# A change to a kernel

A Trainium2 kernel in raw Bass. Each change is traced through the code before it is run; then its result is given, and at the end why.

## The inputs

From the reference program:

~~~python
D_MODEL = 1024
BATCH = 1
SEQ = 512
DEPTH = 2
MEM_LEN = 256
D_FF = 2816
FFN_RES = 0.5
EPS = 1e-6
MIX_W = D_MODEL
CONV_W = D_MODEL // 4
CONV_LEN = 3
HG_HEAD_DIM = 64
HG_W = 3 * D_MODEL // 8
HG_HEADS = HG_W // HG_HEAD_DIM
HG_EXP_CLIP = 80.0
RW_HEAD_DIM = 64
RW_W = MIX_W - CONV_W - HG_W
RW_HEADS = RW_W // RW_HEAD_DIM
RW_DECAY_RANK = 64
RW_A_RANK = 64
RW_G_RANK = 128
RW_PROJ = 3 * RW_W + RW_DECAY_RANK + RW_A_RANK + RW_G_RANK
RW_SPLITS = (RW_W, 2 * RW_W, 3 * RW_W, 3 * RW_W + RW_DECAY_RANK, 3 * RW_W + RW_DECAY_RANK + RW_A_RANK)
RW_DECAY_SCALE = 0.606531
RW_GN_EPS = 64e-5
CONV_PROJ = 3 * CONV_W
HG_PROJ = 4 * HG_W
IN_W = CONV_PROJ + HG_PROJ + RW_PROJ
CHUNK = 64
XA_HEADS = 4
XA_HEAD_DIM = D_MODEL // XA_HEADS
DEPTH_2 = 1
A_HEADS = 4
A_QK_DIM = 64
A_V_DIM = 2 * A_QK_DIM
B_HEADS = 4
B_HEAD_DIM = 64
DILATED_PATTERNS = ((128, 1), (512, 4), (2048, 16))
DILATED_BLK = 128
C_HEADS = 4
C_HEAD_DIM = 64
IDX_HEADS = 8
IDX_DIM = 64
TOPK_MAX = 256
def setup_inputs(seed=0):
    out = dict(first_inputs(seed))
    for name, value in second_inputs(seed + 1).items():
        if name != "x":
            out[name + "_2"] = value
    return out
def setup_inputs(seed=0):
    import zlib
    import numpy as np
    out = dict(_drawn_inputs(seed))
    spreads = {}
    factors = {'conv_b': 3.071,
     'hgrn_lb_logits': 6.726,
     'hgrn_norm': 4.168,
     'rwkv_k_k': 6.96,
     'rwkv_ln_w': 4.694,
     'xattn_norm': 8.0,
     'mem_norm': 7.561,
     'ffn2_norm': 3.686,
     'lam_q1_2': 5.905,
     'lam_k1_2': 5.002,
     'norm_mem_2': 5.256,
     'norm_memkv_2': 3.691,
     'conv_b_2': 11.724,
     'lam_q2_2': 3.824,
     'lam_k2_2': 3.001}
    for name, (base, spread) in spreads.items():
        noise = np.random.default_rng([zlib.crc32(name.encode()), seed]).standard_normal(out[name].shape)
        drawn = base * np.exp(spread * noise) if base else spread * noise
        out[name] = jnp.asarray(drawn.astype(out[name].dtype))
    for name, factor in factors.items():
        out[name] = (out[name] * factor).astype(out[name].dtype)
    return out
~~~

## The kernel

This version passes the check below. Parts that the changes do not touch are left out, as marked.

~~~python
from contextlib import ExitStack, contextmanager
import math
import numpy as np
import concourse.bass as bass
from concourse import mybir
F32 = mybir.dt.float32
F32R = mybir.dt.float32r
I32 = mybir.dt.int32
ALU = mybir.AluOpType
ACT = mybir.ActivationFunctionType
AX = mybir.AxisListType
P = 128
D = 1024
S = 512
# ... lines 15 to 26 left out
RING = 5
# ... lines 28 to 50 left out
for _name, _n in (("ident", 128), ("ones", 128), ("pair", 128), ("eye", 64), ("lev", 64 * len(LEVELS)),
                  ("odd", 64), ("low", 32 * (len(LEVELS) - 1)), ("before", 64), ("upto", 64), ("runs", 512),
# ... lines 53 to 56 left out
def constants():
# ... lines 58 to 61 left out
    put("ident", np.eye(P))
# ... lines 63 to 73 left out
    put("runs", (np.arange(S) % C != 0)[None, :])
# ... lines 75 to 106 left out
class Core:
    def __init__(self, nc, held):
        self.nc = nc
        at = (nc.sbuf_base + 31) // 32 * 32
# ... lines 111 to 156 left out
        self.ps = held.enter_context(nc.psum_tensor("ps", [P, 8, 512], F32))
        self.loaded = [held.enter_context(nc.semaphore(f"loaded{j}")) for j in range(RING)]
        self.n_loaded = [0] * RING
        self.rows = nc.dram_tensor("bias_rows", (HEADS, REACH), F32, kind="Internal").ap()
# ... lines 161 to 163 left out
    def c(self, name):
        return self.const[:, CONST[name][0]:CONST[name][0] + CONST[name][1]]
    def v1(self, name, k):
        at = self.layer * NV1 + VEC1[name][0] + k
# ... lines 168 to 172 left out
    def load_block(self, sp, j, block):
        rows, row, width = block
        sp.dma_start(self.ring[j][:, 0:width], rows[row]).then_inc(self.loaded[j], 16)
        self.n_loaded[j] += 16
        return self.n_loaded[j]
def blocks(rows, row0, width, n):
    return [(rows, row0 + i, width) for i in range(n)]
def rms_norm(core, src, gain, n_tok=S, dst=None, parts=None):
# ... lines 181 to 216 left out
class Stream:
    def __init__(self, core, halved, parted, used):
        self.core, self.halved, self.parted, self.used = core, halved, parted, used
# ... lines 220 to 225 left out
        core, total = self.core, len(self.plan)
# ... lines 227 to 233 left out
        core.ahead = []
# ... lines 235 to 237 left out
    def split_hi(self, act, n):
        if n >= len(self.plan):
            return
        core, j, width = self.core, n % RING, self.plan[n][2]
        act.wait_ge(core.loaded[j], self.values[n])
        act.activation(core.w_hi[j][:, 0:width], core.ring[j][:, 0:width], ACT.Copy).then_inc(self.halved, 1)
    def split_lo(self, dve, n):
        if n >= len(self.plan):
            return
        core, j, width = self.core, n % RING, self.plan[n][2]
        dve.wait_ge(self.halved, n + 1)
        dve.tensor_tensor(core.w_lo[j][:, 0:width], core.ring[j][:, 0:width], core.w_hi[j][:, 0:width].bitcast(F32),
                          ALU.subtract).then_inc(self.parted, 1)
    def multiply(self, pe, n, k_tiles, x, out, ready=None, aside=None):
        core, j = self.core, n % RING
# ... lines 253 to 282 left out
        self.core, self.sems = core, dict(zip(names, sems))
# ... lines 284 to 299 left out
        ph, core = self.phase, self.phase.core
# ... lines 301 to 305 left out
        ph, core = self.phase, self.phase.core
# ... lines 307 to 316 left out
        ph, core = self.phase, self.phase.core
# ... lines 318 to 320 left out
        ph, core = self.phase, self.phase.core
# ... lines 322 to 324 left out
        ph, core = self.phase, self.phase.core
# ... lines 326 to 330 left out
class TwoNorms(Norm):
# ... lines 332 to 338 left out
        ph, core = self.phase, self.phase.core
# ... lines 340 to 343 left out
        ph, core = self.phase, self.phase.core
# ... lines 345 to 353 left out
        ph, core = self.phase, self.phase.core
        pe.wait_ge(ph["gathered2"], KD)
        pe.matmul(core.ps[:, 6, :], core.c("ones"), core.total2, start=True, stop=True).then_inc(ph["summed2"], 1)
    def tensor_columns(self, pe):
        ph, core = self.phase, self.phase.core
        pe.wait_ge(ph["known"], self.no + 1)
        for q in range(4):
            last = pe.matmul(core.ps[:, 7, q:q + 1], core.root[:, q * P:(q + 1) * P], core.c("ident")[:, 0:1], start=True,
# ... lines 362 to 364 left out
        ph, core = self.phase, self.phase.core
# ... lines 366 to 368 left out
        ph, core = self.phase, self.phase.core
        act.wait_ge(ph["step"], 2)
        act.activation(core.total2, core.total2, ACT.Sqrt, bias=core.eps(),
                       scale=1.0 / D).then_inc(ph["rooted2"], 1)
# ... lines 373 to 377 left out
        ph, core = self.phase, self.phase.core
# ... lines 379 to 386 left out
        ph, core = self.phase, self.phase.core
# ... lines 388 to 393 left out
        core = self.phase.core
# ... lines 395 to 409 left out
class Part:
    def __init__(self, phase, its_blocks, banks, norm=None):
        self.phase, self.core, self.blocks, self.banks, self.norm = phase, phase.core, its_blocks, banks, norm
        self.n = len(its_blocks)
        phase.stream.add(self)
    def bank(self, i):
# ... lines 416 to 437 left out
class Gated(Part):
# ... lines 439 to 445 left out
    def tensor_all(self, pe):
        ph = self.phase
        for i in range(self.n):
# ... lines 449 to 451 left out
            ph.stream.multiply(pe, self.first + i, KD, tiles_of(self.x), self.core.ps[:, self.bank(i), :], ready)
# ... lines 453 to 467 left out
    def vector(self, dve, i):
        ph, core, p = self.phase, self.core, self.base + i // 2
        self.done(dve, i)
        ps = core.ps[:, self.bank(i), :]
# ... lines 472 to 483 left out
class ConvGated(Part):
# ... lines 485 to 498 left out
    def tensor_all(self, pe):
        ph = self.phase
        for i in range(self.n):
# ... lines 502 to 504 left out
            ph.stream.multiply(pe, self.first + i, KD, tiles_of(self.x), self.core.ps[:, self.bank(i), :], ready)
# ... lines 506 to 541 left out
        ph, core, k = self.phase, self.core, p - self.base // 2
# ... lines 543 to 545 left out
    def vector(self, dve, i):
        ph, core, n = self.phase, self.core, self.base + i
# ... lines 548 to 550 left out
        dve.tensor_tensor(self.raw[:, n % 4, 2:S + 2], core.ps[:, self.bank(i), :], core.root[:, :],
# ... lines 552 to 563 left out
class Onto(Part):
# ... lines 565 to 568 left out
    def tensor_all(self, pe, aside=None, within=None):
        ph = self.phase
        for i in range(self.n):
# ... lines 572 to 576 left out
            ph.stream.multiply(pe, self.first + i, self.k_tiles, self.x, self.core.ps[:, self.bank(i), :], ready,
# ... lines 578 to 584 left out
    def vector(self, dve, i):
        ph, core = self.phase, self.core
        self.done(dve, i)
        h = core.resid[:, i, :]
        dve.scalar_tensor_tensor(h, core.ps[:, self.bank(i), :], self.scale, h, ALU.mult, ALU.add).then_inc(ph["added"], 1)
# ... lines 590 to 594 left out
class Project(Part):
# ... lines 596 to 600 left out
    def tensor_all(self, pe, aside=None):
        ph, ring = self.phase, len(self.banks)
        for i in range(self.n):
# ... lines 604 to 608 left out
            ph.stream.multiply(pe, self.first + i, KD, self.x, self.core.ps[:, self.bank(i), 0:self.n_tok], ready)
# ... lines 610 to 612 left out
    def scalar(self, act, i):
        if self.norm is None:
            self.done(act, i)
            act.activation(self.dst(i), self.core.ps[:, self.bank(i), 0:self.n_tok], ACT.Copy).then_inc(self.phase["copied"], 1)
    def vector(self, dve, i):
        if self.norm is not None:
            self.done(dve, i)
            dve.tensor_tensor(self.dst(i), self.core.ps[:, self.bank(i), :], self.core.root[:, :],
# ... lines 621 to 628 left out
        ph, core = self.phase, self.core
# ... lines 630 to 659 left out
class MixIn(Project):
    def __init__(self, phase, io, layer, norm, first_banks):
        core = phase.core
# ... lines 663 to 680 left out
    def tensor_all(self, pe):
        ph, core = self.phase, self.core
        for i in range(self.n):
# ... lines 684 to 694 left out
            ph.stream.multiply(pe, self.first + i, KD, self.x, core.ps[:, self.bank(i), :], ready)
# ... lines 696 to 705 left out
        ph, core = self.phase, self.core
# ... lines 707 to 764 left out
    def vector_aside(self, dve, i, link):
        ph, core, p = self.phase, self.core, self.core.big
# ... lines 767 to 792 left out
        if i in (6, 7):
            for m in range(1) if i == 6 else range(1, 3):
                dve.tensor_tensor_scan(three(self.b)[:, m], core.c("runs"), three(self.t2)[:, m], 0.0, ALU.mult,
# ... lines 796 to 830 left out
class Select:
# ... lines 832 to 836 left out
        core = phase.core
        self.phase, self.core = phase, core
# ... lines 839 to 857 left out
        at = (i - self.SCORES) * self.PER_BLOCK
        return range(at, at + self.PER_BLOCK) if 0 <= at < self.n_parts else ()
    def tensor(self, pe, i):
        ph, core, ps = self.phase, self.core, self.core.ps
        if i == self.WEIGHTS:
            pe.wait_ge(ph["projected"], self.n_projected + 6)
            pe.wait_ge(ph["step"], 1)
            for q in range(QT):
                last = pe.matmul(ps[:, 6, 8 * q:8 * q + 8], self.weights[:, q * P:(q + 1) * P], core.c("ident")[:, 0:8],
# ... lines 867 to 877 left out
    def scalar(self, act, i):
        ph, ps = self.phase, self.core.ps
        for n in self.now(i):
            width = (self.of(n)[0] + 1) * P
# ... lines 882 to 884 left out
            act.activation(self.part[:, n % 2, 0:width], ps[:, 4 + n % 4, 0:width], ACT.Relu,
                           scale=64 ** -0.5).then_inc(ph["clipped"], 1)
    def vector(self, dve, i):
        ph, core, n_rounds = self.phase, self.core, TOPK // 8
# ... lines 889 to 893 left out
        for n in self.now(i):
            k, h = self.of(n)
            width = (k + 1) * P
            dve.wait_ge(ph["clipped"], n + 1)
            weight = core.small[:, 72 + 8 * k + h:73 + 8 * k + h]
            part, work = self.part[:, n % 2, 0:width], self.work[:, k - 1, 0:width]
# ... lines 900 to 960 left out
        self.phase, self.core, self.dram, self.gain = phase, phase.core, dram, gain
# ... lines 962 to 1006 left out
class Attend:
    def __init__(self, phase, q, mk, mv, parts, n_projected, n_copied):
        self.phase, self.core, self.q, self.mk, self.mv, self.parts = phase, phase.core, q, mk, mv, parts
# ... lines 1010 to 1020 left out
        ph, ps = self.phase, self.core.ps
# ... lines 1022 to 1032 left out
    def turn(self, pe, h, k):
        ph, ps = self.phase, self.core.ps
# ... lines 1035 to 1037 left out
        for i in range(4):
            last = pe.transpose(ps[:, self.turned_bank(h, k), i * P:(i + 1) * P], self.prob[:, h % 2, i, k * P:(k + 1) * P],
                                self.core.c("ident"))
        last.then_inc(ph["turned"], 1)
    def gather(self, pe, h, d):
        ph, ps = self.phase, self.core.ps
# ... lines 1044 to 1080 left out
        ph, ps = self.phase, self.core.ps
# ... lines 1082 to 1121 left out
        ph, ps = self.phase, self.core.ps
# ... lines 1123 to 1168 left out
        self.phase, self.core = phase, phase.core
# ... lines 1170 to 1188 left out
        core = phase.core
# ... lines 1190 to 1192 left out
        at = phase.given["hidden"]
# ... lines 1194 to 1212 left out
        core, big = phase.core, phase.core.big
        self.phase, self.core = phase, core
# ... lines 1215 to 1239 left out
        self.o.tensor_all(pe, within=lambda k: self.attend.tensor_within(pe, k))
    def scalar_all(self, act):
        st = self.phase.stream
        self.mixed.scalar_all(act)
        self.memory.scalar_squares(act)
        for i in range(KD):
            self.out.scalar(act, i)
            st.split_hi(act, self.out.first + i + LEAD)
            if i == 2:
                self.memory.scalar_root(act)
            if i == 3:
                self.memory.scalar_upper(act)
        self.keys.scalar_all(act)
        self.values.scalar_all(act)
        self.norm.scalar_root(act)
        for i in range(KD):
            st.split_hi(act, self.query.first + i + LEAD)
            self.attend.scalar_beside(act, i)
        self.attend.scalar_rest(act)
        self.o.scalar_all(act)
    def vector_all(self, dve):
        st = self.phase.stream
        self.mixed.vector_all(dve)
        self.memory.vector_joins(dve)
        for i in range(KD):
            self.out.vector(dve, i)
            st.split_lo(dve, self.out.first + i + LEAD)
            if i == 2:
                self.memory.vector_root(dve)
            if i == 4:
                self.memory.vector_lower(dve)
        self.keys.vector_all(dve)
        self.values.vector_all(dve)
        self.norm.vector_root(dve)
        for i in range(KD):
            self.attend.vector_before(dve, i)
            self.query.vector(dve, i)
            st.split_lo(dve, self.query.first + i + LEAD)
            self.attend.vector_beside(dve, i)
        self.attend.vector_rest(dve)
        self.o.vector_all(dve)
def tokens_of(a):
    return lambda m, q: a[:, m, q * P:(q + 1) * P]
def to_token_major(core, moves):
    ps = core.ps
    n_moves = len(moves)
    with stage(core.nc, "turned", "copied_a", "copied_v") as (block, turned, copied_a, copied_v):
        @block.tensor
        def _(pe):
            for n, (src, _) in enumerate(moves):
                for q in range(4):
                    if n >= 2:
                        pe.wait_ge(copied_v if n % 2 else copied_a, 4 * (n // 2 - 1) + q + 1)
                    for m in range(3):
                        last = pe.transpose(ps[:, 4 * (n % 2) + q, m * P:(m + 1) * P], src(m, q),
                                            core.c("ident"))
                    last.then_inc(turned, 1)
        @block.scalar
        def _(act):
            for n in range(0, n_moves, 2):
                for q in range(4):
                    act.wait_ge(turned, 4 * n + q + 1)
                    act.activation(moves[n][1][:, q, :], ps[:, q, 0:384], ACT.Copy).then_inc(copied_a, 1)
        @block.vector
        def _(dve):
            for n in range(1, n_moves, 2):
                for q in range(4):
                    dve.wait_ge(turned, 4 * n + q + 1)
                    dve.tensor_copy(moves[n][1][:, q, :], ps[:, 4 + q, 0:384]).then_inc(copied_v, 1)
def half(h):
    return slice(C * h, C * h + C)
CORNERS = ((0, 0), (1, 1), (0, 1), (1, 0))
SYSTEMS = [(m, h, 2 * q + r) for m in range(3) for q in range(NCH // 2) for h, r in CORNERS]
def by_head(ps, base, m, h, c, n=1):
# ... lines 1314 to 1319 stand in the diff
    three = lambda a: a.rearrange("p (m t) -> p m t", m=3)
    q, k, v, g = (big[:, n:n + 3, :] for n in (HQ, HF, HI, HG))
    b, ke, qe = u[0], u[3], u[4]
    v_n, ke_n = (u[n].rearrange("p (q f) -> p q f", q=4) for n in (6, 7))
    att = u[8]
    dec = core.small[:, 32:56]
    to_token_major(core, [(tokens_of(v), v_n), (tokens_of(three(ke)), ke_n)])
    gap = [u[1], u[2], u[3]]
    with stage(nc, "step", "gapped", "grown", "formed", "scored", "picked", "moved", "lora_g") as (
            block, step, gapped, grown, formed, scored, picked, moved, lora_g):
        @block.sync
        def _(sp):
            sp.dma_start(core.scr[:, 5, 512:512 + 384], g2[layer]).then_inc(lora_g, 16)
            sp.wait_ge(lora_g, 16)
        @block.vector
        def _(dve):
            link = chain(dve, step)
            link(dve.memset(att, 0.0))
            def differences(n):
                size = LEVELS[n]
                cut = lambda a: a.rearrange("p (n s t) -> p n s t", s=2, t=size)
                ref = cut(b)[:, :, 0, size - 1:size].to_broadcast([P, U3 // 2 // size, size])
                if n >= 3:
                    dve.wait_ge(scored, n - 1)
                dve.tensor_tensor(cut(gap[n % 3])[:, :, 1], cut(b)[:, :, 1], ref, ALU.subtract).then_inc(gapped, 1)
                dve.tensor_tensor(cut(gap[n % 3])[:, :, 0], ref, cut(b)[:, :, 0], ALU.subtract).then_inc(gapped, 1)
            def form(n):
                cut = lambda a: a.rearrange("p (n s t) -> p n s t", s=2, t=LEVELS[n])
                dve.wait_ge(grown, n + 1)
                for side, x in ((1, q), (0, k)):
                    dve.tensor_tensor(cut(gap[n % 3])[:, :, side], cut(gap[n % 3])[:, :, side],
                                      cut(flat(x))[:, :, side], ALU.mult).then_inc(formed, 1)
            def pick(n):
                mask = core.c("eye") if n == 0 else core.c("lev")[:, (n - 1) * C:n * C]
                dve.wait_ge(scored, n + 1)
                if n:
                    dve.wait_ge(picked, 4 * n)
                size = LEVELS[n - 1] if n else C
                later = lambda a: (a.rearrange("p (k s t) -> p k s t", s=2, t=size)[:, :, 1] if n else
                                   a.rearrange("p (k t) -> p k t", t=C))
                mask = later(mask).bitcast(I32)
                for half_banks in range(4):
                    bank = 4 * (n % 2) + half_banks
                    to = later(att[:, half_banks * 384:(half_banks + 1) * 384])
                    dve.copy_predicated(to.rearrange("p (n k) t -> p n k t", n=6),
                                        mask.unsqueeze(1).to_broadcast([P, 6, *mask.shape[1:]]),
                                        later(ps[:, bank, 0:384]).rearrange("p (n k) t -> p n k t", n=6)).then_inc(picked, 1)
            differences(0)
            for n in range(len(LEVELS)):
                if n + 1 < len(LEVELS):
                    differences(n + 1)
                form(n)
                pick(n)
            pick(len(LEVELS))
            dve.wait_ge(picked, 4 * (len(LEVELS) + 1))
        @block.scalar
        def _(act):
            act.activation(core.y[:, 0:2, :], big[:, 0:2, :], ACT.Copy).then_inc(moved, 1)
            for n in range(len(LEVELS)):
                act.wait_ge(gapped, 2 * (n + 1))
                act.activation(gap[n % 3], gap[n % 3], ACT.Exp).then_inc(grown, 1)
        @block.tensor
# ... lines 1382 to 1387 stand in the diff
                for m, h, c in SYSTEMS:
                    cols = slice(c * C, (c + 1) * C)
                    src = three(gap[(n - 1) % 3])[half(h), m, cols]
                    last = pe.matmul(by_head(ps, 4 * (n % 2), m, h, c), k[half(h), m, cols] if n == 0 else src,
                                     q[half(h), m, cols] if n == 0 else src, start=True, stop=True)
                last.then_inc(scored, 1)
    o = three(u[2])
    kv = u[3].rearrange("p (c f) -> p c f", c=NCH)
    state = core.spare[:, 0:9 * 192].rearrange("p (c f) -> p c f", c=9)
    sq, roots = three(u[0]), core.small[:, 64:88]
    with stage(nc, "inside", "added", "taken", "copied", "step", "carried", "crossed", "summed_v", "squared", "meant",
               "rooted", "inverted", "spread", "scaled", "gated") as (
            block, inside, added, taken, copied, step, carried, crossed, summed_v, squared, meant, rooted, inverted,
            spread, scaled, gated):
        if layer == 0:
            @block.sync
            def _(sp):
                sp.dma_start(core.skewed.rearrange("p (h x) -> p h x", h=HEADS),
                             core.rows.unsqueeze(0).to_broadcast([P, HEADS, REACH])).then_inc(core.bias_kept, 16)
        @block.tensor
        def _(pe):
            chunk_updates(pe, ps, added, ke_n, v_n)
            for m in range(3):
                if m == 2:
                    pe.wait_ge(taken, 2)
                chunk_outputs(pe, ps, inside, lambda m, h, c: [
                    (v_n[half(c % 2), c // 2, (2 * m + h) * C:(2 * m + h + 1) * C], att_of(att, m, h, c))], 4, [m])
            pe.wait_ge(carried, 1)
            pe.wait_ge(taken, 4)
            for m in range(3):
                if m:
                    pe.wait_ge(copied, m)
                state_outputs(pe, ps, crossed, state, lambda m, h, c: three(qe)[half(h), m, c * C:(c + 1) * C], 2, [m])
            pe.wait_ge(copied, 3)
            for m in range(3):
                pe.wait_ge(squared, m + 1)
                sums_by_token(pe, core, 0, m, sq[:, m, :]).then_inc(meant, 1)
            pe.wait_ge(inverted, 1)
            for m in range(3):
                spread_to_heads(pe, core, 1 + m, m, roots).then_inc(spread, 1)
        @block.scalar
        def _(act):
            act.wait_ge(added, 1)
            take_updates(act, ps, kv, taken)
            for m in range(3):
                act.wait_ge(inside, m + 1)
                copy_by_parity(act, ps, m, o, copied, 4)
            for m in range(3):
                act.wait_ge(summed_v, 2 * (m + 1))
                act.activation(sq[:, m, :], o[:, m, :], ACT.Square).then_inc(squared, 1)
            act.wait_ge(meant, 3)
            act.activation(roots, ps[:, 0, 0:24], ACT.Sqrt, bias=core.eps(), scale=1.0 / C).then_inc(rooted, 1)
        @block.vector
        def _(dve):
            link = chain(dve, step)
            link(dve.memset(state[:, 0, :], 0.0))
            dve.wait_ge(taken, 4)
            dv = dec.rearrange("p (m c) -> p m c", m=3)
            for c in range(NCH):
                s3 = lambda x: x.rearrange("p (m e) -> p m e", m=3)
                link(dve.tensor_tensor(s3(state[:, c + 1, :]), s3(state[:, c, :]),
                                       dv[:, :, c:c + 1].to_broadcast([P, 3, C]), ALU.mult))
                link(dve.tensor_tensor(state[:, c + 1, :], state[:, c + 1, :], kv[:, c, :], ALU.add))
            dve.engine_nop().then_inc(carried, 1)
            for m in range(3):
                dve.wait_ge(crossed, m + 1)
                dve.wait_ge(copied, m + 1)
                for h in range(2):
                    dve.tensor_tensor(o[half(h), m, :], o[half(h), m, :], ps[half(h), (2 * m + h + 2) % 8, :],
                                      ALU.add).then_inc(summed_v, 1)
            dve.wait_ge(summed_v, 6)
            dve.wait_ge(rooted, 1)
            dve.reciprocal(roots, roots).then_inc(inverted, 1)
# ... lines 1461 to 1468 left out
def sums_by_token(pe, core, bank, m, squares):
    for q in range(4):
        at = (4 * m + q) * 2
        last = pe.matmul(core.ps[:, bank, at:at + 2], squares[:, q * P:(q + 1) * P], core.c("pair")[:, 0:P:C],
                         start=True, stop=True)
    return last
def spread_to_heads(pe, core, bank, m, roots):
    for q in range(4):
        for h in range(2):
            at = (4 * m + q) * 2 + h
            last = pe.matmul(core.ps[half(h), bank, q * P:(q + 1) * P], roots[:, at:at + 1].to_broadcast([P, C]),
                             core.c("ident"), start=True, stop=True)
    return last
def att_of(att, m, h, c):
    at = ((h * 4 + c // 2) * 3 + m) * C
    return att[half(c % 2), at:at + C]
def chunk_outputs(pe, ps, done, terms, base=0, tiles=range(3)):
# ... lines 1486 to 1491 left out
def copy_by_parity(act, ps, m, o, taken, base=0):
    dst = o[:, m, :].rearrange("p (q r t) -> p r q t", r=2, t=C)
    bank = (base + 2 * m) % 8
    act.activation(dst, ps[:, bank:bank + 2, 0:256].rearrange("p r (q t) -> p r q t", t=C), ACT.Copy).then_inc(taken, 1)
# ... lines 1496 to 1503 left out
def take_updates(act, ps, kv, taken):
    dst = kv.rearrange("p (b q r) f -> p b q r f", b=2, r=2)
    for bank in range(4):
        r, b = divmod(bank, 2)
        act.activation(dst[:, b, :, r, :], ps[:, bank, 0:384].rearrange("p (q f) -> p q f", q=2),
# ... lines 1509 to 1513 left out
                last = pe.matmul(ps[half(h), (base + 2 * m + h) % 8, c * C:(c + 1) * C], state[half(h), c, m * C:(m + 1) * C],
                                 q(m, h, c), start=True, stop=True)
        last.then_inc(done, 1)
def by_parity(ps, m, h, c):
    r = c % 2
    n = c // 2 * 3 + m
    return ps[half(r), 4 * r + 2 * h + n // 8, n % 8 * C:(n % 8 + 1) * C]
def rwkv(core):
    nc, ps, big = core.nc, core.ps, core.big
    s = [core.scr[:, n, :] for n in range(9)]
    a = [flat(big[:, 3 * n:3 * n + 3, :]) for n in range(9)]
    spare = core.spare
    three = lambda x: x.rearrange("p (m t) -> p m t", m=3)
    r, k, v = a[6], a[7], a[8]
    lora_w, lora_g = core.scr[:, 5, 0:384], core.scr[:, 5, 512:512 + 384]
    log_w, gate_a, cum_w, kk = flat(big[:, 2:5, :]), s[4], s[6], s[7]
    g, bonus = a[0], a[1]
    ar = flat(big[:, 6:12, :]).rearrange("p (w m c t) -> p w m c t", w=2, m=3, c=NCH)
    a_flat = a[2]
    b_hat, k_hat = a[4], a[5]
    dec = core.small[:, 32:56]
    chunks = lambda x: x.rearrange("p (m c t) -> p m c t", m=3, c=NCH)
    roots = core.small[:, 64:88]
    with stage(nc, "step", "squared", "summed", "rooted", "inverted", "spread", "rated", "bonus_sum", "shifted",
               "grown", "low_rank", "opened", "cum") as (
            block, step, squared, summed, rooted, inverted, spread, rated, bonus_sum, shifted, grown, low_rank, opened, cum):
        norm, prod, e_in, e_out, e_prev = s[0], s[1], s[2], s[3], s[8]
        @block.vector
        def _(dve):
            link = chain(dve, step)
            for m in range(3):
                dve.tensor_tensor_scan(three(cum_w)[:, m], core.c("runs"), three(log_w)[:, m], 0.0, ALU.mult,
                                       ALU.add).then_inc(cum, 1)
            dve.wait_ge(cum, 3)
            dve.tensor_tensor(e_prev, cum_w, log_w, ALU.subtract).then_inc(shifted, 1)
            for m in range(3):
                link(dve.tensor_scalar(three(kk)[:, m], three(k)[:, m], core.v1("k_k", m), None, ALU.mult))
            dve.tensor_tensor(norm, kk, kk, ALU.mult).then_inc(squared, 1)
            dve.wait_ge(opened, 3)
            for m in range(3):
                link(dve.tensor_scalar(three(prod)[:, m], three(gate_a)[:, m], -1.0, core.v1("k_a", m), ALU.add, ALU.mult))
            link(dve.scalar_tensor_tensor(k, prod, 1.0, k, ALU.add, ALU.mult))
            for m in range(3):
                last = dve.scalar_tensor_tensor(three(prod)[:, m], three(r)[:, m], core.v1("r_k", m), three(k)[:, m],
                                                ALU.mult, ALU.mult)
                if m < 2:
                    link(last)
            last.then_inc(rated, 1)
            dve.wait_ge(rooted, 1)
            link(dve.tensor_scalar(roots, roots, 1e-12, None, ALU.max))
            dve.reciprocal(roots, roots).then_inc(inverted, 1)
            dve.wait_ge(spread, 1)
            link(dve.tensor_tensor(three(kk), three(kk), ps[:, 0:3, :], ALU.mult))
            dve.wait_ge(grown, 3)
            e4 = chunks(e_in)
            link(dve.tensor_copy(dec.rearrange("p (m c) -> p m c", m=3), e4[:, :, :, C - 1]))
            for m in range(3):
                link(dve.tensor_tensor(ar[:, 1, m], chunks(r)[:, m], e4[:, m], ALU.mult))
                link(dve.scalar_tensor_tensor(ar[:, 0, m], chunks(kk)[:, m], -1.0, chunks(e_prev)[:, m], ALU.mult,
                                              ALU.mult))
            link(dve.tensor_tensor(b_hat, kk, gate_a, ALU.mult))
            link(dve.tensor_tensor(b_hat, b_hat, e_out, ALU.mult))
            link(dve.tensor_tensor(k_hat, k, e_out, ALU.mult))
            dve.wait_ge(bonus_sum, 1)
            link(dve.tensor_tensor(three(bonus), three(v), ps[:, 3:6, :], ALU.mult))
        @block.tensor
        def _(pe):
            for m in range(3):
                pe.matmul(ps[:, m, :], lora_w[half(1), m * P:(m + 1) * P], big[half(1), RWA, :], start=True,
                          stop=True).then_inc(low_rank, 1)
            for m in range(3):
                pe.matmul(ps[:, 3 + m, :], lora_g[:, m * P:(m + 1) * P], big[:, RG, :], start=True,
                          stop=True).then_inc(low_rank, 1)
            pe.wait_ge(squared, 1)
# ... lines 1588 to 1593 stand in the diff
                last = spread_to_heads(pe, core, m, m, roots)
            last.then_inc(spread, 1)
            pe.wait_ge(rated, 1)
# ... lines 1597 to 1602 stand in the diff
                act.wait_ge(low_rank, m + 1)
                act.activation(three(gate_a)[:, m], ps[:, m, :], ACT.Sigmoid, bias=core.v1("a0", m)).then_inc(opened, 1)
            act.wait_ge(shifted, 1)
            for m in range(3):
                act.wait_ge(low_rank, m + 4)
                act.activation(three(g)[:, m], ps[:, 3 + m, :], ACT.Copy).then_inc(opened, 1)
            act.wait_ge(summed, 1)
            act.activation(roots, ps[:, 6, 0:24], ACT.Sqrt).then_inc(rooted, 1)
            act.activation(e_in, cum_w, ACT.Exp).then_inc(grown, 1)
            act.activation(e_out, cum_w, ACT.Exp, scale=-1.0).then_inc(grown, 1)
            act.activation(e_prev, e_prev, ACT.Exp).then_inc(grown, 1)
    v_n, k_n, b_n, a_n = (s[n].rearrange("p (q f) -> p q f", q=4) for n in range(4))
    to_token_major(core, [(tokens_of(three(v)), v_n), (tokens_of(three(k_hat)), k_n),
                          (tokens_of(three(b_hat)), b_n), (tokens_of(three(a_flat)), a_n)])
    n_t, ka, rb, rk, inv = s[4], s[5], s[6], s[7], s[8]
    inv_t = a[4]
    wide = lambda w: ps[:, :, 0:384].rearrange("p b (m w t) -> p w b m t", m=3, w=2)[:, w]
    place = lambda buf: buf.rearrange("p (b m t) -> p b m t", b=8, m=3)
    many = lambda mask, n, k=None: mask.unsqueeze(1).unsqueeze(1).to_broadcast([P, n, k or 24 // n, C])
    with stage(nc, "made", "masked", "inverse", "step") as (block, made, masked, inverse, step):
        pair_of = lambda buf, q: place(buf).rearrange("p (h q) m t -> p q h m t", h=2)[:, q]
        made_pair = lambda w, q: ps[:, 2 * q:2 * q + 2, 0:384].rearrange("p h (m w t) -> p w h m t", m=3, w=2)[:, w]
        @block.tensor
        def _(pe):
# ... lines 1627 to 1632 stand in the diff
                            c = 2 * q + r
                            last = pe.matmul(ps[half(r), 2 * q + h, 128 * m:128 * (m + 1)], chunks(lhs)[half(h), m, c, :],
                                             ar[half(h), :, m, c], start=True, stop=True)
                    last.then_inc(made, 1)
            pe.wait_ge(masked, 16)
            for g in range(2):
                for m in range(3):
                    for q in (2 * g, 2 * g + 1):
                        for h, r in CORNERS:
                            c = 2 * q + r
                            last = pe.matmul(ps[half(r), 2 * g + h, 192 * (q % 2) + C * m:192 * (q % 2) + C * (m + 1)], ar[half(h), 0, m, c],
                                             chunks(b_hat)[half(h), m, c, :], start=True, stop=True)
                last.then_inc(made, 1)
        @block.vector
        def _(dve):
            for n, (from_a, from_r) in enumerate(((n_t, rb), (ka, rk))):
                for q in range(NCH // 2):
                    dve.wait_ge(made, 4 * n + q + 1)
                    dve.tensor_tensor(pair_of(from_a, q), made_pair(0, q), many(core.c("before"), 2, 3),
                                      ALU.mult).then_inc(masked, 1)
                    dve.tensor_tensor(pair_of(from_r, q), made_pair(1, q), many(core.c("upto"), 2, 3),
                                      ALU.mult).then_inc(masked, 1)
            for g in range(2):
                dve.wait_ge(made, 9 + g)
                dve.tensor_tensor(inv.rearrange("p (h g n t) -> p g h n t", h=2, g=2, n=6)[:, g],
                                  ps[:, 2 * g:2 * g + 2, 0:384].rearrange("p h (n t) -> p h n t", t=C),
                                  many(core.c("odd"), 2, 6), ALU.mult).then_inc(inverse, 1)
            dve.wait_ge(masked, 16)
            dve.tensor_tensor(place(inv_t), place(n_t), many(core.c("lev")[:, 0:C], 8), ALU.mult).then_inc(inverse, 1)
            dve.wait_ge(inverse, 2)
            inv_q = inv.rearrange("p (b n t) -> p b n t", b=4, n=6)
            dve.tensor_tensor(inv_q, inv_q, many(core.c("eye"), 4), ALU.add).then_inc(step, 1)
            dve.wait_ge(inverse, 3)
            dve.tensor_tensor(place(inv_t), place(inv_t), many(core.c("eye"), 8), ALU.add).then_inc(step, 1)
            dve.wait_ge(step, 2)
    sizes = LEVELS[1:]
    n_merge = len(sizes)
    xs = [a[5], a[7]]
    with stage(nc, "blank", "made_x", "took_x", "made_t", "took_t", "made_tt", "took_tt") as (
            block, blank, made_x, took_x, made_t, took_t, made_tt, took_tt):
        columns = lambda t, side, size: t.rearrange("p (k s t) -> p k s t", s=2, t=size)[:, :, side]
        banks = lambda r, place: ps[half(r), 4 * place + 2 * r:4 * place + 2 * r + 2, :].rearrange(
            "p b t -> p (b t)")[:, 0:12 * C]
        of_head = lambda t, h: t[:, h * U3 // 2:(h + 1) * U3 // 2]
        def products(pe, h, place, lhs, rhs, done):
            for m in range(3):
                for q in range(NCH // 2):
                    for r in range(2):
                        n, c = q * 3 + m, 2 * q + r
                        last = pe.matmul(ps[half(r), 4 * place + 2 * r + n // 8, n % 8 * C:(n % 8 + 1) * C],
                                         att_of(lhs, m, h, c), att_of(rhs, m, h, c), start=True, stop=True)
            last.then_inc(done, 1)
        @block.tensor
        def _(pe):
            for n in range(n_merge):
                x, more = xs[n % 2], n < n_merge - 1
                if n:
                    pe.wait_ge(took_t, 4 * n)
                products(pe, 0, 0, n_t, inv, made_x)
                if n:
                    pe.wait_ge(took_tt, 4 * n)
                products(pe, 1, 1, n_t, inv, made_x)
                pe.wait_ge(blank, n + 1)
                pe.wait_ge(took_x, 4 * n + 2)
                if more:
                    products(pe, 0, 0, inv_t, x, made_t)
                    pe.wait_ge(took_x, 4 * n + 4)
                    products(pe, 0, 1, x, inv_t, made_tt)
                    pe.wait_ge(took_t, 4 * n + 2)
                    products(pe, 1, 0, inv_t, x, made_t)
                    pe.wait_ge(took_tt, 4 * n + 2)
                    products(pe, 1, 1, x, inv_t, made_tt)
                else:
# ... lines 1706 to 1809 left out
                    if c < NCH - 1:
                        for m in range(3):
                            last = pe.matmul(ps[half(h), 4 + h, m * C:(m + 1) * C], onto_state[half(h), c, m * C:(m + 1) * C],
                                             state[half(h), c, m, h * C:(h + 1) * C], start=True, stop=True)
                        last.then_inc(made, 1)
                if c == 1:
                    pe.wait_ge(grown_r, 4)
                for m in range(3):
                    at = (4 * m + c // 2) % 8 * C
                    last = pe.matmul(ps[:, c % 2 + m // 2 * 2, at:at + C], state[:, c, m, :], ar[:, 1, m, c],
                                     start=False, stop=(m >= 1 and c >= NCH - 2))
            last.then_inc(crossed, 1)
        @block.gpsimd
        def _(pool):
            pool.memset(spare[:, 0:NCH * 384], 0.0).then_inc(blank, 1)
        @block.scalar
        def _(act):
            for dst, made, taken in ((q1, first_v, taken_1), (from_v, solved, taken_v)):
                act.wait_ge(made, 1)
                for h in range(2):
                    act.activation(of_head(dst, h), solved_of(4, h), ACT.Copy).then_inc(taken, 1)
            act.wait_ge(updated, 1)
            act.wait_ge(blank, 1)
            for h, there in ((0, state_0), (1, state_1)):
                act.activation(state[half(h), 1, :, h * C:(h + 1) * C], m3(ps[half(h), 4, 0:192]), ACT.Copy).then_inc(there, 1)
            to = kv.rearrange("p (b q r) f -> p b q r f", b=2, r=2)
            for r, b, q0, n in ((1, 0, 0, 2), (0, 0, 1, 1), (0, 1, 0, 2), (1, 1, 0, 1)):
                act.activation(to[:, b, q0:q0 + n, r, :],
                               ps[:, 4 + 2 * r + b, q0 * 192:(q0 + n) * 192].rearrange("p (q f) -> p q f", q=n),
                               ACT.Copy).then_inc(taken_kv, 1)
            act.wait_ge(out_0, 1)
            act.wait_ge(crossed, 1)
            for m in range(2):
                act.activation(apart(three(y)[:, m]), tile_out(m), ACT.Copy).then_inc(y_done, 1)
        @block.vector
        def _(dve):
            dve.wait_ge(started, 1)
            for h in range(2):
                dve.tensor_copy(of_head(from_state, h), solved_of(0, h)).then_inc(taken_s, 1)
            dve.wait_ge(joined, 1)
            to = onto_state.rearrange("p (b q r) f -> p b q r f", b=2, r=2)
            for r, b, q0, n in ((1, 0, 0, 2), (0, 0, 1, 1), (0, 1, 0, 2), (1, 1, 0, 1)):
                before = 4 * b + 2 * q0 + r - 1
                dve.tensor_tensor(
                    to[:, b, q0:q0 + n, r, :].rearrange("p q (m e) -> p q m e", m=3),
                    ps[:, 2 * r + b, q0 * 192:(q0 + n) * 192].rearrange("p (q m e) -> p q m e", q=n, m=3),
                    dv[:, :, before:before + 2 * n - 1:2].rearrange("p m q -> p q m").unsqueeze(3).to_broadcast([P, n, 3, C]),
                    ALU.mult).then_inc(scaled_w, 1)
            dve.wait_ge(read_out, 1)
            for m in range(3):
                to = ar[:, 1, m].rearrange("p (q r) t -> p r q t", r=2)
                dve.tensor_tensor(to, to, tile_out(m), ALU.add).then_inc(grown_r, 1)
            dve.wait_ge(grown_r, 3)
            dve.tensor_tensor(ar[:, 1, :, 1:], ar[:, 1, :, 1:],
                              dv[:, :, 0:NCH - 1].unsqueeze(3).to_broadcast([P, 3, NCH - 1, C]),
                              ALU.mult).then_inc(grown_r, 1)
            dve.wait_ge(taken_kv, 4)
            for c in range(1, NCH - 1):
                for h, there, made in ((0, state_0, step_0), (1, state_1, step_1)):
                    dve.wait_ge(made, c)
                    dve.tensor_tensor(state[half(h), c + 1, :, h * C:(h + 1) * C], m3(kv[half(h), c, :]),
                                      m3(ps[half(h), 4 + h, 0:192]), ALU.add).then_inc(there, 1)
            dve.wait_ge(crossed, 1)
            dve.tensor_copy(apart(three(y)[:, 2]), tile_out(2)).then_inc(y_done, 1)
            dve.wait_ge(y_done, 3)
    with stage(nc, "meant", "centred", "squared", "var_sum", "rooted", "inverted", "spread", "scaled", "shifted",
               "gated") as (block, meant, centred, squared, var_sum, rooted, inverted, spread, scaled, shifted, gated):
        sq = three(s[5])
        tile = lambda t, m: three(t)[:, m]
        @block.tensor
        def _(pe):
            for m in range(3):
                pe.matmul(ps[:, m, :], core.c("pair"), tile(y, m), start=True, stop=True).then_inc(meant, 1)
# ... lines 1883 to 1891 stand in the diff
                act.wait_ge(centred, m + 1)
                act.activation(sq[:, m], tile(y, m), ACT.Square).then_inc(squared, 1)
            act.wait_ge(var_sum, 3)
            act.activation(roots, ps[:, 6, 0:24], ACT.Sqrt, bias=core.eps(1), scale=1.0 / C).then_inc(rooted, 1)
        @block.vector
        def _(dve):
            for m in range(3):
                dve.wait_ge(meant, m + 1)
                dve.scalar_tensor_tensor(tile(y, m), ps[:, m, :], -1.0 / C, tile(y, m), ALU.mult,
                                         ALU.add).then_inc(centred, 1)
            dve.wait_ge(rooted, 1)
            dve.reciprocal(roots, roots).then_inc(inverted, 1)
            dve.wait_ge(squared, 3)
            for m in range(3):
                dve.wait_ge(spread, m + 1)
                dve.scalar_tensor_tensor(tile(y, m), tile(y, m), core.v1("ln_w", m), ps[:, 3 + m, :], ALU.mult,
                                         ALU.mult).then_inc(scaled, 1)
            for m in range(3):
                dve.wait_ge(scaled, m + 1)
                dve.scalar_tensor_tensor(tile(y, m), tile(y, m), core.v1("ln_b", m), tile(bonus, m), ALU.add,
                                         ALU.add).then_inc(shifted, 1)
            for m in range(3):
                dve.wait_ge(shifted, m + 1)
                dve.tensor_tensor(core.y[:, 5 + m, :], tile(y, m), tile(g, m), ALU.mult).then_inc(gated, 1)
            dve.wait_ge(gated, 3)
A_HEADS, B_HEADS, C_HEADS, IDX = 4, 4, 4, 8
HEADS = A_HEADS + B_HEADS + C_HEADS
AQ, AK, BQ, BK, CQ, CK, IQ, VN, IK = 0, 4, 8, 10, 12, 14, 16, 20, 28
IK_BLOCK = VN
QT = S // P
def block2_attention(core):
    nc, ps, big = core.nc, core.ps, core.big
    bias = core.scr[:, 0:4, :].rearrange("p a t -> p (a t)").rearrange("p (h k) -> p h k", h=HEADS)
    unpicked = core.scr[:, 4, :].rearrange("p (n k) -> p n k", n=3)
    free = flat(core.scr[:, 5:9, :])
    probs = free[:, 0:4 * 2 * S].rearrange("p (n w k) -> p n w k", n=4, w=2)
    turned_sb = free[:, 4 * 2 * S:4 * 3 * S].rearrange("p (n k) -> p n k", n=4)
    v_n = flat(big[:, VN:VN + 8, :]).rearrange("p (t f) -> p t f", t=QT)
    stats = core.small[:, 0:32].rearrange("p (n w x) -> p n w x", n=4, w=2)
    out = core.y
    units = [(h, i) for h in range(HEADS) for i in range(QT)]
    def maps(h):
        if h < 4:
            return [(AQ + h, AK + h, w) for w in range(2)]
        n = h % 4
        q, k = (BQ, BK) if h < 8 else (CQ, CK)
        return [(q + n // 2, k + n // 2, n % 2)]
    n_maps = np.cumsum([0] + [len(maps(h)) for h, _ in units]).tolist()
    with stage(nc, "scored", "topped", "exped", "inverted", "shared", "turned", "turned_out", "gathered",
               "stored", "weighted", "picked") as (
            block, scored, topped, exped, inverted, shared, turned, turned_out, gathered, stored,
            weighted, picked):
        @block.tensor
        def _(pe):
            def scores(n):
                h, i = units[n]
                if n >= 2:
                    pe.wait_ge(topped, n_maps[n - 1])
                for q, k, w in maps(h):
                    pe.matmul(ps[:, 2 * (n % 2) + w, 0:(i + 1) * P], big[half(w), q, i * P:(i + 1) * P],
                              big[half(w), k, 0:(i + 1) * P], start=True, stop=True).then_inc(scored, 1)
            def turn(n):
                h, i = units[n]
                pe.wait_ge(shared, n + 1)
                if n >= 2:
                    pe.wait_ge(turned_out, n - 1)
                for k in range(i + 1):
                    last = pe.transpose(ps[:, 4 + n % 2, k * P:(k + 1) * P], probs[:, n % 4, 0, k * P:(k + 1) * P],
                                        core.c("ident"))
                last.then_inc(turned, 1)
            def gather(n):
                h, i = units[n]
                pe.wait_ge(turned_out, n + 1)
# ... lines 1965 to 1982 left out
        def _(dve):
            def turn_of(n, done):
# ... lines 1985 to 1990 left out
                if new:
                    h, i = new
                    width = (i + 1) * P
                    if n >= 4:
                        dve.wait_ge(turned, n - 3)
                    for w, (_, _, row) in enumerate(maps(h)):
                        dve.wait_ge(scored, n_maps[n] + w + 1)
                        s = ps[:, 2 * (n % 2) + row, 0:width]
                        kept = probs[:, n % 4, w, 0:width]
                        if h >= 8 and i:
                            dve.tensor_tensor(kept, s, unpicked[:, i - 1, 0:width], ALU.add).then_inc(picked, 1)
# ... lines 2002 to 2024 left out
        def _(act):
            def exps(n):
                h, i = units[n]
                width = (i + 1) * P
                for w in range(len(maps(h))):
                    act.wait_ge(topped, n_maps[n] + w + 1)
                    s = probs[:, n % 4, w, 0:width]
# ... lines 2032 to 2056 left out
    with stage(nc, "squared", "summed", "rooted", "inverted", "spread", "step") as (
# ... lines 2058 to 2065 left out
        def _(pe):
# ... lines 2067 to 2073 left out
            for h in range(4):
                for q in range(4):
                    last = pe.matmul(ps[:, h, q * P:(q + 1) * P], roots[:, 4 * h + q:4 * h + q + 1].to_broadcast([P, P]),
                                     core.c("ident"), start=True, stop=True)
# ... lines 2078 to 2092 left out
    at = layer * NV1 + VEC1[name][0]
# ... lines 2094 to 2096 left out
        core = Core(nc, held)
# ... lines 2098 to 2106 left out
def setup(core, io):
# ... lines 2108 to 2130 left out
    with stage(core.nc, "step", "shifted", "exped", "prod", "summed", "weighed", "bias_made", "bias_copied") as (
# ... lines 2132 to 2137 left out
        def _(pe):
            for n, width in enumerate((512, REACH - 512)):
                last = pe.matmul(core.ps[0:HEADS, 1 + n, 0:width], table, reach_in[:, 512 * n:512 * n + width], start=True,
# ... lines 2141 to 2184 left out
    core = phase.core
# ... lines 2186 to 2387 left out
~~~

## The check

Each version is built for the chip and then run in the instruction-level simulator with its race detector on. The run must end, and the outputs must be finite and agree with the reference within bounds. A version can fail by a data race, a semaphore race, a deadlock, NaN or inf, wrong values, a read of memory that it has not written, or a refusal by the build. The simulator fills memory that was never written with NaN and refuses most reads of bytes that still belong to an earlier tile.

## Change 1, to the kernel above

~~~diff
--- before.py
+++ after.py
@@ -1314,6 +1314,9 @@
     q, r = divmod(c, 2)
     col = (q % (2 // n)) * 192 * n + m * C * n
     return ps[half(r), base + h * 2 * n + q // (2 // n), col:col + C * n]
+def keep_at_work(pe, core, bank, times, at=0, width=512):
+    for _ in range(times):
+        pe.matmul(core.ps[:, bank, at:at + width], core.c("ident"), core.c("runs")[:, 0:width], start=True, stop=True)
 def hgrn(core, g2, layer):
     nc, ps, big = core.nc, core.ps, core.big
     u = [core.scr[:, n, :] for n in range(9)]
@@ -1382,6 +1385,7 @@
         def _(pe):
             for n in range(len(LEVELS) + 1):
                 if n:
+                    keep_at_work(pe, core, 4 * (n % 2), 5, 384, P)
                     pe.wait_ge(formed, 2 * n)
                 if n >= 2:
                     pe.wait_ge(picked, 4 * (n - 1))
@@ -1588,6 +1592,7 @@
             for m in range(3):
                 last = sums_by_token(pe, core, 6, m, three(norm)[:, m])
             last.then_inc(summed, 1)
+            keep_at_work(pe, core, 7, 1)
             pe.wait_ge(inverted, 1)
             pe.wait_ge(opened, 6)
             for m in range(3):
@@ -1597,6 +1602,7 @@
             for m in range(3):
                 last = pe.matmul(ps[:, 3 + m, :], core.c("pair"), three(prod)[:, m], start=True, stop=True)
             last.then_inc(bonus_sum, 1)
+            keep_at_work(pe, core, 7, 6)
         @block.scalar
         def _(act):
             for m in range(3):
@@ -1627,6 +1633,7 @@
             for n, lhs in enumerate((b_hat, k_hat)):
                 for q in range(NCH // 2):
                     if n:
+                        keep_at_work(pe, core, 2 * q, 4, 384, P)
                         pe.wait_ge(masked, 2 * (q + 1))
                     for m in range(3):
                         for h, r in CORNERS:
@@ -1883,9 +1890,11 @@
             for m in range(3):
                 pe.wait_ge(squared, m + 1)
                 sums_by_token(pe, core, 6, m, sq[:, m]).then_inc(var_sum, 1)
+            keep_at_work(pe, core, 7, 1)
             pe.wait_ge(inverted, 1)
             for m in range(3):
                 spread_to_heads(pe, core, 3 + m, m, roots).then_inc(spread, 1)
+            keep_at_work(pe, core, 7, 6)
         @block.scalar
         def _(act):
             for m in range(3):
~~~

### Trace

1. Hunks in order.
- `keep_at_work`: new helper. PE matmuls into `core.ps[:, bank, at:at + width]` with operands `ident` and `runs`; no semaphore.
- `hgrn`: for n >= 1, five matmuls into bank `4 * (n % 2)`, columns 384 to 511, before both waits.
- `rwkv` first stage: one matmul into bank 7 after `summed`, six into bank 7 after `bonus_sum`.
- `rwkv` "made" stage: for n = 1, four matmuls into bank `2 * q`, columns 384 to 511, before the `masked` wait.
- Last `rwkv` stage: one and then six matmuls into bank 7.

2. Are the operands legal and written? `ident` is a 128 by 128 constant, already used as a matmul operand. `runs` is put as `(np.arange(S) % C != 0)[None, :]`, and `c()` returns `self.const[:, ...]`, all partitions; the passing scan `dve.tensor_tensor_scan(three(cum_w)[:, m], core.c("runs"), ...)` reads it against tiles of the same partitions. Width 512 fp32 is 2 KiB, one bank; 384+128 = 512 ends at the bank's end. K = 128, M = 128, output partitions 0 to 127. The operands raise no complaint.

3. Does bank 7 collide in the first `rwkv` stage? PE there writes banks 0 to 2, 3 to 5 and 6; the DVE reads 0:3 and 3:6, ACT reads 0 to 2, 3 to 5 and 6. Bank 7 has no reader in the printed lines. The trailing six precede `to_token_major`, whose move 1 writes banks 4 to 7 on PE; matmuls complete in program order, as the Trainium skill's "TensorE: Matmul & The Clock Gate" states, and `dve.wait_ge(turned, 4 * n + q + 1)` follows a later transpose. Bank 7 is thus free.

4. The last stage: PE writes banks 0 to 2, 6 and 3 to 5; readers take `ps[:, m, :]`, `ps[:, 6, 0:24]` and `ps[:, 3 + m, :]`. Bank 7 is again unread.

5. `hgrn`, by hand. At n = 1 the target is bank 4, which nothing in this stage has used yet. At n = 2 the target is bank 0. Group 0 filled banks 0 to 3, and `pick(0)` reads `later(ps[:, bank, 0:384])` for bank 0 first. Is `pick(0)` finished when the five matmuls issue? Before them PE has passed only `pe.wait_ge(formed, 2)` at n = 1 (no `picked` wait there). `formed` reaches 2 at the end of `form(0)`, and the DVE then enters `pick(0)`. The `picked >= 4` wait at n = 2 stands after the new call. So PE may write bank 0 while DVE reads bank 0.

6. Middle trip n = 3: target bank 4, reader `pick(1)` on banks 4 to 7. PE has passed `formed >= 4` and `picked >= 4`, which covers `pick(0)` only. For the last trip n = L (L levels), passed waits cover `pick(L-3)`; `pick(L-2)` reads the target bank. The same gap stands on every trip from 2.

7. Do disjoint columns close it? The bytes differ, 0:384 against 384:512, and the start flag clears written-bits rather than data, so values survive. However, the Trainium skill's "PSUM — Partial Sum Buffer" states that two engines on one bank and quadrant at once collide, disjoint columns included, and that guarding must be by bank × quadrant. The fill covers all four quadrants, and so does the read. Columns do not close it.

8. The "made" stage. At n = 1, q = 0: PE has issued all n = 0 groups, with no wait on `masked`. DVE reads `made_pair(0, 0)` and `made_pair(1, 0)`, banks 0 and 1, after `made >= 1`. The fill writes bank 0 before `pe.wait_ge(masked, 2)`. At q = 1, PE has passed `masked >= 2`, exactly when DVE turns to banks 2 and 3; the fill goes to bank 2 before `masked >= 4`. At q = 3, `masked >= 6` has passed, DVE works on banks 6 and 7, the fill writes bank 6. Where PE arrives ahead of the DVE, these write the very bank being drained.

9. Does any semaphore count shift? The fills increment nothing, so `scored`, `made`, `summed` and `spread` totals are unchanged; no deadlock or semaphore race comes from them.

10. Weighing: values and counts survive and bank 7 is clean. The `hgrn` fill from n = 2 and the `made` fill put an unordered PE write into a bank that the DVE is reading; the former would be met first. The remaining doubt is whether the detector judges by bank or by bytes, since the columns are disjoint. The forecast is a PSUM bank conflict reported as a data race.

Verdict before the run: it fails with a data race (chance of passing: 27 in 100).

### Result

The version failed with a data race.

~~~text
PsumBankConflict: PSUM bank conflict (core 0): PE WRITE(ps) and the earlier DVE READ(ps) both use PSUM bank 0, partitions 0-31, and nothing orders them: the earlier instruction is DVE instruction #334 and engine PE is only synchronized with DVE instructions through #333.
Prior Instruction I-4063 : DVE CopyPredicated wait:S[scored]>=1 out=[dt.float32@scr_68_set+12288:[[13824, 128], [1, 384]]] in=[dt.int32@const_77_set+384:[[1824, 128], [0, 6], [1, 64]], dt.float32@ps_set:[[4096, 128], [1, 384]]]  update:S[picked]++1
Current Instruction I-4249 :  PE Matmult out=[dt.float32@ps_set+384:[[4096, 128], [1, 128]]] in=[dt.float32@const_77_set+1184:[[1824, 128], [1, 128]], dt.float32@const_77_set:[[1824, 128], [1, 128]]] start_tensor_calc=True stop_tensor_calc=True tile_size=(128, 128) tile_position=(0, 0) 
~~~

## Trying a fix

Steps 5 and 6 found it: PE I-4249 is the n = 2 fill of bank 0, DVE #334 (I-4063) `pick(0)`'s first read; PE is synchronized only through #333. Step 8's "made" fill has the same slip. Each fill must follow the wait covering its bank's reader.

~~~diff
--- before.py
+++ after.py
@@ -1385,9 +1385,9 @@
         def _(pe):
             for n in range(len(LEVELS) + 1):
+                if n >= 2:
+                    pe.wait_ge(picked, 4 * (n - 1))
                 if n:
                     keep_at_work(pe, core, 4 * (n % 2), 5, 384, P)
                     pe.wait_ge(formed, 2 * n)
-                if n >= 2:
-                    pe.wait_ge(picked, 4 * (n - 1))
                 for m, h, c in SYSTEMS:
                     cols = slice(c * C, (c + 1) * C)
@@ -1634,6 +1634,6 @@
                 for q in range(NCH // 2):
                     if n:
+                        pe.wait_ge(masked, 2 * (q + 1))
                         keep_at_work(pe, core, 2 * q, 4, 384, P)
-                        pe.wait_ge(masked, 2 * (q + 1))
                     for m in range(3):
                         for h, r in CORNERS:
~~~

`picked >= 4 * (n - 1)` covers `pick(n - 2)`, the last reader of the target banks, and `masked >= 2 * (q + 1)` covers both reads of pair q. The DVE runs `pick(n - 2)` before `form(n - 1)`, so exchanging the PE waits creates no cycle, and no count changes. The remaining risk is a left-out reader of bank 7 or a stage boundary that does not order the fills; the printed lines make that unlikely. Chance of passing: 88 in 100.

The patched version passed the check.

The pass confirms the order for the `hgrn` and "made" hunks together; the "made" hunk was not tested alone, nor was the patched version run on a chip. The patch cures the fault with waits that already stood there. It gives up part of the change: in the "made" stage no fill is issued ahead of its own pair's `masked` wait. In `hgrn` the fill still precedes the `formed` wait.

## Why change 1 failed

The rule is that of the Trainium skill's "PSUM — Partial Sum Buffer": engines must be kept apart by bank and quadrant, at whatever columns. Before the change, in the two stages at fault, the `picked` and `masked` waits stood ahead of each PE write that goes back into a bank the DVE reads. A run on a chip could go wrong too, where the two accesses meet in time: that page gives a `PSUM_COLLISION` error and mostly wrong data for colliding reads. This was not run on a chip.

The trace in hindsight. The forecast was right. Step 5 decided it, and step 7 gave the rule that makes disjoint columns no defence. The result settles the doubt of step 10: between two engines in PSUM the detector judges by bank and partitions, not by bytes. No message shows the second place, the "made" fill of step 8; the code gives the same gap, and the patched version moves that call behind its wait. The patched version keeps the bank 7 fills and passes, which agrees with steps 3 and 4, though what other stages do with bank 7 is partly left out.

To carry over. When PE writes are put ahead of a wait, check that a wait already passed orders PE behind the other engines' earlier reads and writes of that PSUM bank in the same quadrants; unused columns there give no protection.
